# A change to a kernel

A Trainium2 kernel in Tile. Each change is traced through the code before it is run; then its result is given, and at the end why.

## The inputs

From the reference program:

~~~python
D_MODEL = 2048
BATCH = 1
SEQ = 256
DEPTH = 1
DEC_BATCH = 1
DEC_SEQ = 64
PAST_LEN = 128
CHUNK = 64
Q_BLOCK = 128
EPS = 1e-6
NEG = -1e30
N_BRANCH = 4
BRANCH_W = D_MODEL // 4
HEAD_D = 64
H_A = BRANCH_W // HEAD_D
H_B = BRANCH_W // HEAD_D
N_PREV_CHUNKS = 8
B_REACH = N_PREV_CHUNKS * CHUNK
REL_CLIP = 256
H_C = BRANCH_W // (2 * HEAD_D)
T5_BUCKETS = 32
T5_MAX_DIST = 512
H_D = BRANCH_W // HEAD_D
MLA_NOPE = 64
MLA_ROPE = 32
MLA_V = 64
Q_LORA = 3 * D_MODEL // 16
KV_LORA = D_MODEL // 16
ROPE_THETA = 10000.0
MLA_SCALE = (MLA_NOPE + MLA_ROPE) ** -0.5
IN_WIDTHS = (3 * BRANCH_W, 3 * BRANCH_W, 3 * BRANCH_W, Q_LORA + KV_LORA + MLA_ROPE,
             N_BRANCH * BRANCH_W, N_BRANCH * D_MODEL)
D_IN = sum(IN_WIDTHS)
SPLIT_POINTS = tuple(int(c) for c in np.cumsum(IN_WIDTHS)[:-1])
kernel_name = 'hybrid_streaming_encoder_step'
_first_inputs = setup_inputs
_narrow_inputs = setup_inputs
~~~

The reference program's inputs, by name, type and shape:

~~~text
x_prompt: float32 [1, 256, 2048]
x_sample: float32 [1, 64, 2048]
cache_sb_k: float32 [1, 1, 128, 8, 64]
cache_sb_v: float32 [1, 1, 128, 8, 64]
cache_band_k: float32 [1, 1, 128, 8, 64]
cache_band_v: float32 [1, 1, 128, 8, 64]
cache_diff_k: float32 [1, 1, 128, 4, 2, 64]
cache_diff_v: float32 [1, 1, 128, 4, 128]
cache_mla_ckv: float32 [1, 1, 128, 128]
cache_mla_krope: float32 [1, 1, 128, 32]
norm_pre: float32 [1, 2048]
norm_post: float32 [1, 2048]
w_in: float32 [1, 2048, 15392]
band_bias: float32 [1, 513, 8]
t5_table: float32 [32, 4]
diff_lambda: float32 [1, 4, 64]
diff_subln: float32 [1, 128]
mla_q_norm: float32 [1, 384]
mla_w_q_up: float32 [1, 384, 768]
mla_kv_norm: float32 [1, 128]
mla_w_kv_up: float32 [1, 128, 1024]
w_branch: float32 [1, 4, 512, 2048]
w_out: float32 [1, 2048, 2048]
~~~

## The kernel

This version passes the check below. Parts that the changes do not touch are left out, as marked.

~~~python
import math
from contextlib import ExitStack
import numpy as np
import concourse.bass as bass
import concourse.tile as tile
from concourse import mybir
from concourse._compat import with_exitstack
F32 = mybir.dt.float32
F32R = mybir.dt.float32r
AF = mybir.ActivationFunctionType
OP = mybir.AluOpType
AX = mybir.AxisListType
D = 2048
KC = D // 128
SP = 256
SS = 64
T = SP + SS
PAST = 128
EPS = 1e-6
NEG = -1e30
DIN = 15392
COL_A, COL_B, COL_C, COL_D, COL_G, COL_M = 0, 1536, 3072, 4608, 5152, 7200
MLA_SCALE = 96.0 ** -0.5
LAM_INIT = 0.8 - 0.6 * math.exp(-0.0)
NCP = 192
C_TRI, C_MD, C_MS, C_CS, C_OH = 0, 128, 384, 512, 832
NCE = 1216
def make_consts():
# ... lines 29 to 44 left out
    cq = np.concatenate([np.tile(cos, (8, 1)), np.tile(sin, (8, 1))], axis=1).astype(np.float32)
# ... lines 46 to 53 left out
def hybrid_streaming_kernel(ctx, tc, ins, outs):
    nc = tc.nc
    ctx.enter_context(tc.manual_schedule())
    PSUM = bass.MemoryType.PSUM
    def flat(ap, spec):
        return ap.rearrange(spec)
# ... lines 60 to 69 left out
    def rows(ap):
        names = "l b s" + "".join(" d%d" % i for i in range(len(ap.shape) - 3))
        tail = " ".join("d%d" % i for i in range(len(ap.shape) - 3))
        return ap.rearrange(f"{names} -> (l b s) ({tail})")
    O = {k: v if len(v.shape) == 2 else rows(v) for k, v in outs.items() if k not in ("xp", "xs")}
    CKT = {"A": ins["sb_k_t"], "B": ins["band_k_t"], "C": ins["diff_k_t"]}
    CV = {"A": rows(ins["cache_sb_v"]), "B": rows(ins["cache_band_v"]), "C": rows(ins["cache_diff_v"])}
    OUTK = {"A": "o_sb_k_t", "B": "o_band_k_t", "C": "o_diff_k_t"}
    OUTV = {"A": ("sb_v_p", "sb_v_s"), "B": ("band_v_p", "band_v_s"), "C": ("diff_v_p", "diff_v_s")}
    cpool = ctx.enter_context(tc.tile_pool(name="cpool", bufs=1))
    wpool = ctx.enter_context(tc.tile_pool(name="wpool", bufs=1))
    xpool = ctx.enter_context(tc.tile_pool(name="xpool", bufs=1))
    sgpool = ctx.enter_context(tc.tile_pool(name="sgpool", bufs=1))
    dpool = ctx.enter_context(tc.tile_pool(name="dpool", bufs=1, space=bass.MemoryType.DRAM))
    psm = ctx.enter_context(tc.tile_pool(name="psm", bufs=2, space=PSUM))
    psa = ctx.enter_context(tc.tile_pool(name="psa", bufs=4, space=PSUM))
    turn = [0]
    def new_pm():
        turn[0] ^= 1
        return psm.tile([128, 2, 512], F32, name="pm", tag=f"pm{turn[0]}", bufs=1)
    def spare_pm():
        return psm.tile([128, 2, 512], F32, name="sp", tag=f"pm{turn[0] ^ 1}", bufs=1)
    def att():
        return psa.tile([128, 512], F32, name="att", tag="att", bufs=4)
    ppool_ctx = ExitStack()
    ppool = ppool_ctx.enter_context(tc.tile_pool(name="ppool", bufs=1))
    xf = ppool.tile([128, KC, T + 1], F32, name="xf")
    xsq = ppool.tile([128, KC, T], F32, name="xsq")
    cp = cpool.tile([128, NCP], F32, name="cp")
    ident, sel = cp[:, 0:128], cp[:, 128:192]
    wkr = ppool.tile([128, KC, 32], F32, name="wkr")
    nrm = cpool.tile([128, 24], F32, name="nrm")
    npost = nrm[:, 0:16]
    def load_x(a, b, q=nc.sync, r=slice(0, 128)):
        q.dma_start(xf[r, a:b, :], ins["x_t"][r, a:b, :])
    eps = cpool.tile([128, 1], F32, name="eps")
    nc.gpsimd.memset(eps, EPS)
    warm = cpool.tile([128, 1], F32, name="warm")
    ones = cpool.tile([128, 128], F32, name="ones")
    nc.gpsimd.memset(ones, 1.0)
    spin = spare_pm()[:, 0]
    for _ in range(8):
        nc.tensor.matmul(spin[:, 0:128], ones, ones, start=True, stop=True)
    xhi = xpool.tile([128, KC, T], F32R, name="xhi", tag="xhi")
    xlo = xpool.tile([128, KC, T], F32R, name="xlo", tag="xlo")
    gate = xpool.tile([128, 4, 4, T], F32, name="gate", tag="gate")
    rstat = cpool.tile([128, 8], F32, name="rstat")
    rbc = cpool.tile([128, 2, T], F32, name="rbc")
    def rb(n, i=0, rows=slice(0, 128), cols=slice(0, T)):
        w = cols.stop - cols.start
        r = rbc[rows, i:i + 1, cols]
        return r[:, 0] if n == 1 else r.to_broadcast([rows.stop - rows.start, n, w])
    def scaled(out, ps, n, i=0, rows=slice(0, 128), cols=slice(0, T)):
        nc.vector.tensor_tensor(out, ps, rb(n, i, rows, cols), op=OP.mult)
    NRAW, NHL = 4, 4
    units = []
    def std_unit(src, kn, cols, mm, post=None):
        units.append(dict(src=src, kn=kn, cols=cols, mm=mm, post=post))
    def emit_load(u):
        load_part(nc.sync, u, 0, u["kn"])
    def load_part(q, u, k0, k1, c0=0, c1=None, r=slice(0, 128)):
        kn, c = u["kn"], u["cols"]
        if "raw" not in u:
            u["raw"] = wpool.tile([128, 1024], F32, name="raw", tag="raw", bufs=NRAW)
        raw = u["raw"][:, :kn * c].rearrange("p (k c) -> p k c", k=kn)
        src = u["src"].rearrange("(k p) c -> p k c", p=128)
        q.dma_start(raw[r, k0:k1, c0:c1], src[r, k0:k1, c0:c1])
    def hi_part(u, a, b):
        if "hi" not in u:
            u["hi"] = wpool.tile([128, 1024], F32R, name="whi", tag="whi", bufs=NHL)
            u["lo"] = wpool.tile([128, 1024], F32R, name="wlo", tag="wlo", bufs=NHL)
        nc.scalar.activation(u["hi"][:, a:b], u["raw"][:, a:b], AF.Copy)
    def lo_part(u, a, b):
        nc.vector.tensor_tensor(u["lo"][:, a:b], u["raw"][:, a:b], u["hi"][:, a:b].bitcast(F32), op=OP.subtract)
    def emit_split(u):
        n = u["kn"] * u["cols"]
        hi = wpool.tile([128, 1024], F32R, name="whi", tag="whi", bufs=NHL)
        raw = u["raw"][:, :n]
        lo = wpool.tile([128, 1024], F32R, name="wlo", tag="wlo", bufs=NHL)
        h, l = hi[:, :n], lo[:, :n]
        if u.get("perm"):
            raw = raw.rearrange("p (h t c) -> p t h c", t=2, c=64)
            h = h.rearrange("p (t h c) -> p t h c", t=2, c=64)
            l = l.rearrange("p (t h c) -> p t h c", t=2, c=64)
        nc.scalar.activation(h, raw, AF.Copy)
        nc.vector.tensor_tensor(l, raw, h.bitcast(F32), op=OP.subtract)
        u["hi"], u["lo"] = hi, lo
    def mm3(out, wh, wl, xh, xl, first, last):
        nc.tensor.matmul(out, wh, xh, start=first, stop=False)
        nc.tensor.matmul(out, wh, xl, start=False, stop=False)
        nc.tensor.matmul(out, wl, xh, start=False, stop=last)
    def group(wsrc, r0, c0, KN, xh, xl, post, x0=0, pers=4, cols=256):
        box = {}
        assert pers * cols == 1024
        def mk(j):
            def mm(u):
                if j == 0:
                    box["ps"] = new_pm()
                ps = box["ps"]
                h = u["hi"].rearrange("p (k c) -> p k c", c=cols)
                l = u["lo"].rearrange("p (k c) -> p k c", c=cols)
                for kk in range(pers):
                    k = j * pers + kk
                    for m in range(cols // 128):
                        mm3(ps[:, m, :T], h[:, kk, m * 128:(m + 1) * 128], l[:, kk, m * 128:(m + 1) * 128],
                            xh()[:, x0 + k, :], xl()[:, x0 + k, :], k == 0, k == KN - 1)
            return mm
        for j in range(KN // pers):
            last = j == KN // pers - 1
            std_unit(wsrc[r0 + j * pers * 128:r0 + (j + 1) * pers * 128, c0:c0 + cols], pers, cols, mk(j),
                     (lambda: post(box["ps"])) if last else None)
            units[-1]["left"] = KN // pers - 1 - j if j else 0
    XH, XL = (lambda: xhi), (lambda: xlo)
    def win(c0, post):
        group(w_in, 0, c0, KC, XH, XL, post)
    later = []
    slot = [0]
    def step(gens, active=None):
        for g in list(gens if active is None else gens[:active]):
            if g[1] > slot[0]:
                continue
            try:
                w = next(g[0])
                g[1] = slot[0] + (w or 1)
            except StopIteration:
                gens.remove(g)
    def spare_ok(most):
        return slot[0] >= len(units) or 0 < units[slot[0]].get("left", 0) <= most
    def pair(*gens):
        live = [dict(gen=g, due=0, bar=None) for g in gens]
# ... lines 200 to 221 left out
        def append(self, g):
            super().append([g, 0])
    light, heavy = Queue(), Queue()
    def defer(fn, n=2):
        later.append([slot[0] + n, fn])
    def run_background():
        for e in list(later):
            if e[0] <= slot[0]:
                later.remove(e)
                e[1]()
        step(light)
        if slot[0] >= M["last_q"]:
            step(heavy, 1)
    R = {}
    p1_ctx = ExitStack()
    def open_phase1():
        p1 = p1_ctx.enter_context(tc.tile_pool(name="p1", bufs=1))
        R["p1"] = p1
        ce = p1.tile([128, C_OH], F32, name="ce")
        nc.scalar.dma_start(ce, ins["ce"][:, 0:C_OH])
        oh = p1.tile([128, 384], F32, name="oh", tag="bp", bufs=2)
        nc.scalar.dma_start(oh, ins["ce"][:, C_OH:NCE])
        R["oh"] = oh
        R["ce"] = ce
        cq = p1.tile([128, 2, T], F32, name="cq", tag="vt", bufs=1)
        nc.scalar.dma_start(cq, ins["cq"].rearrange("p (o t) -> p o t", o=2))
        R["cq"] = cq
        R["trr"] = p1.tile([128, 256], F32R, name="trr")
        mdz = p1.tile([128, 256], F32, name="mdz")
        nc.gpsimd.memset(mdz, 0.0)
        nc.gpsimd.memset(mdz[0:64, 192:256], NEG)
        R["mdz"] = mdz
        sm = p1.tile([128, 64], F32, name="smallp")
        R["sm"] = sm
        nc.gpsimd.tensor_copy(sm[:, 0:5], nrm[:, 16:21])
        dl = ins["diff_lambda"].rearrange("l i d -> (l i d)")
        lv = p1.tile([128, 256], F32, name="lv", tag="lv")
        nc.scalar.dma_start(lv, bass.AP(tensor=dl.tensor, offset=dl.offset, ap=[[0, 128], [1, 256]]))
        R["lv"] = lv
        tab = p1.tile([128, 4], F32, name="tab")
        nc.gpsimd.memset(tab, 0.0)
        nc.scalar.dma_start(tab[0:32, :], ins["t5_table"])
        R["tab"] = tab
        scr = dpool.tile([128, 12, 384], F32, name="scr")
        R["scr"] = scr
        bb = ins["bb"]
        nc.scalar.dma_start(scr[:, 0:8, :], bass.AP(tensor=bb.tensor, offset=bb.offset,
                                                    ap=[[0, 128], [384, 8], [1, 384]]))
    def setup_small():
        yield 6
        sm, p1 = R["sm"], R["p1"]
        lv = R["lv"].rearrange("p (a b d) -> p a b d", a=2, b=2)
        pr = p1.tile([128, 2, 64], F32, name="lvp", tag="lvp")
        nc.vector.tensor_tensor(pr, lv[:, :, 0, :], lv[:, :, 1, :], op=OP.mult)
        nc.vector.tensor_reduce(sm[:, 8:10], pr, axis=AX.X, op=OP.add)
        nc.scalar.activation(sm[:, 10:12], sm[:, 8:10], AF.Exp)
        nc.vector.tensor_tensor(sm[:, 12:13], sm[:, 11:12], sm[:, 10:11], op=OP.subtract)
        nc.vector.tensor_scalar(sm[:, 13:14], sm[:, 12:13], -LAM_INIT, None, op0=OP.add)
        nc.vector.memset(sm[:, 14:15], 1.0)
        nc.vector.tensor_copy(sm[64:128, 14:15], sm[64:128, 13:14])
        nc.vector.tensor_scalar(sm[:, 15:16], sm[:, 4:5], 1.0 - LAM_INIT, None, op0=OP.mult)
        nc.scalar.activation(R["trr"][:, 0:128], R["ce"][:, C_TRI:C_TRI + 128], AF.Copy)
        nc.scalar.activation(R["trr"][:, 128:256], ones, AF.Copy)
        yield
        ps = att()
        nc.tensor.matmul(ps[0:4, :384], R["tab"], R["oh"], start=True, stop=True)
        t5 = p1.tile([4, 384], F32, name="t5", tag="t0", bufs=2)
        nc.vector.tensor_copy(t5, ps[0:4, :384])
        t5d = dpool.tile([4, 384], F32, name="t5d")
        nc.gpsimd.dma_start(t5d, t5)
        t = t5d[0]
        nc.gpsimd.dma_start(R["scr"][:, 8:12, :], bass.AP(tensor=t.tensor, offset=t.offset,
                                                          ap=[[0, 128], [384, 4], [1, 384]]))
    def toeplitz(dst, h, c0, n, r=128):
        s = R["scr"][0, h]
        nc.gpsimd.dma_start(dst, bass.AP(tensor=s.tensor, offset=s.offset + 127 + c0,
                                         ap=[[12 * 384 - 1, r], [1, n]]))
    def load_bias(heads):
        p1 = R["p1"]
        bp = p1.tile([128, 2, 256], F32, name="bp", tag="bp", bufs=2)
        bs = p1.tile([128, 192], F32, name="bs", tag="bs", bufs=2)
# ... lines 303 to 311 left out
    def copy_on(i, out, in_):
        if i % 2 == 0:
            nc.vector.tensor_copy(out, in_)
        else:
            nc.scalar.activation(out, in_, AF.Copy)
    def qblk(q, p):
        return q[:, p, 256:384]
    def softmax_front(S, SSp, bias, bsamp, scale, z, mx, st):
        for j in range(2):
            b = bias[j]
            nc.vector.tensor_tensor_reduce(z[:, j * 384:j * 384 + 128], S[j][:, 0:128], b[:, 128:256], scale, -3e38,
                                           OP.add, OP.max, mx[:, 2 * j:2 * j + 1])
            nc.vector.tensor_tensor_reduce(z[:, j * 384 + 128:j * 384 + 384], S[j][:, 128:384], b, scale, -3e38,
                                           OP.add, OP.max, mx[:, 2 * j + 1:2 * j + 2])
        SSp, zs = SSp
        nc.vector.tensor_tensor_reduce(zs, SSp, bsamp, scale, -3e38, OP.add, OP.max, mx[:, 4:5])
        nc.vector.tensor_scalar(mx[:, 5:10], mx[:, 0:5], -1.0, None, op0=OP.mult)
        for c, (a, b) in enumerate(BLK):
            nc.scalar.activation(z[:, a:b], z[:, a:b], AF.Exp, bias=mx[:, 5 + c:6 + c], accum_out=st[:, c:c + 1])
    BLK = ((0, 128), (128, 384), (384, 512), (512, 768), (768, 960))
    def pv64(z, v, vc, n, p):
        o = att()
        for blk, (a, b), first in ((0, (0, 256), True), (1, (128, 256), False), (2, (256, 320), True),
                                   (3, (256, 320), False)):
            for j in range(2):
                nc.tensor.matmul(o[64 * j:64 * j + 64, a:b], v[:, blk, vc + 64 * j:vc + 64 * j + 64], z[j][blk],
                                 start=first, stop=not first)
        put(n, p, o[:, :T])
    done = {}
    def put(n, m, o):
        if done.get(("g", n, m)):
            nc.vector.tensor_tensor(gate[:, n, m, :], o, gate[:, n, m, :], op=OP.mult)
        else:
            nc.scalar.activation(gate[:, n, m, :], o, AF.Copy)
        done[("o", n, m)] = True
    def gate_post(n, m0):
        def post(ps):
            s = R["p1"].tile([128, 2, T], F32, name="sg1", tag="vt", bufs=1)
# ... lines 350 to 367 left out
    def transposes_pt(z, p):
        p1 = R["p1"]
        zt = p1.tile([128, 1024], F32, name="zt", tag="t1", bufs=2)
# ... lines 371 to 374 left out
        else:
            tps = [att(), att()]
            ts = att()[:, 0:256].rearrange("p (a c) -> p a c", a=2)
        for j, tp in enumerate(tps):
            for b in range(3):
                nc.tensor.transpose(tp[:, b * 128:(b + 1) * 128], z[:, j * 384 + b * 128:j * 384 + (b + 1) * 128], ident)
        nc.tensor.transpose(ts[:, 0], z[:, 832:960], ident)
        nc.tensor.transpose(ts[:, 1], z[:, 768:896], ident)
        for j, tp in enumerate(tps):
            copy_on(j, zt[:, j * 384:(j + 1) * 384], tp[:, :384])
        copy_on(1, zt[:, 768:1024].rearrange("p (a c) -> p a c", a=2), ts)
        return zt
    def attn_softmax(kind, n, hf, p, q, k, v, bias_heads=None):
        p1 = R["p1"]
        if kind == "D":
            yield 2
        if bias_heads is not None:
            bp, bsamp = load_bias(bias_heads)
            bias = [bp[:, 0], bp[:, 1 if len(bias_heads) > 1 else 0]]
        else:
            bias = [R["mdz"]] * 2
            bsamp = R["mdz"][:, 0:192]
        z = p1.tile([128, 1024], F32, name="z", tag="t0", bufs=2)
        mx = p1.tile([128, 16], F32, name="mx", tag="mx", bufs=4)
        st = p1.tile([128, 16], F32, name="st", tag="st", bufs=4)
        yield 0, 1
        if p == 0:
            sp = spare_pm()
            S = [sp[:, 0], sp[:, 1]]
        else:
            S = [att(), att()]
        if kind == "D":
            for j in range(2):
                qh = q[:, 2 * p + j, :]
                nc.tensor.matmul(S[j][:, 0:128], qh[:, 0:128], k[:, j, 0:128], start=True, stop=True)
                nc.tensor.matmul(S[j][:, 128:384], qh[:, 128:256], k[:, j, 0:256], start=True, stop=True)
            scale = MLA_SCALE
        else:
            for a, n_k in ((0, 128), (128, 256)):
                for j in range(2):
                    r = slice(64 * j, 64 * j + 64)
                    nc.tensor.matmul(S[j][:, a:a + n_k], q[r, p, a:a + 128], k[r, p, 0:n_k], start=True, stop=True)
            scale = 1.0
        yield 0, 0
# ... lines 419 to 455 left out
        zt = p1.tile([128, 1024], F32, name="zt", tag="t1", bufs=2)
# ... lines 457 to 471 left out
        oc = p1.tile([128, 2, T], F32, name="oc", tag="t2", bufs=2)
# ... lines 473 to 479 left out
    def rnorm(r, sq, n):
        ps = att()
        nc.tensor.matmul(ps[:, :T], ones, sq, start=True, stop=True)
        nc.scalar.activation(r, ps[:, :T], AF.Sqrt, bias=eps, scale=1.0 / n)
        nc.vector.reciprocal(r, r)
    def rnorm_front(sq, n):
        ps = att()
        rs = R["p1"].tile([128, 8], F32, name="rs", tag="rs", bufs=4)
        for t, a in enumerate((0, 128, 192)):
            nc.tensor.matmul(ps[:, 2 * t:2 * t + 2], sq[:, a:a + 128], ones[:, 0:2], start=True, stop=True)
        nc.scalar.activation(rs[:, 0:6], ps[:, 0:6], AF.Sqrt, bias=eps, scale=1.0 / n)
        nc.vector.reciprocal(rs[:, 0:6], rs[:, 0:6])
        return rs
    def rnorm_back(rs):
        ps = att()
        for t, a in enumerate((0, 128, 192)):
            nc.tensor.transpose(ps[:, a:a + 128], rs[:, 2 * t:2 * t + 1].to_broadcast([128, 128]), ident)
        return ps[:, :T]
    def attn_stick(n, hf, p, q, k, v):
        p1 = R["p1"]
        t0 = p1.tile([128, 1024], F32, name="a0", tag="t0", bufs=2)
        t1 = p1.tile([128, 1024], F32, name="a1", tag="t1", bufs=2)
        t2 = p1.tile([128, 1024], F32, name="a2", tag="t2", bufs=2)
        yield 0, 1
        if p == 0:
            sp = spare_pm()
            S = [sp[:, 0], sp[:, 1], sp[:, :, 384:512]]
        else:
            S = [att(), att(), None]
        for kb, a, b in ((0, 0, 256), (128, 256, 384)):
            for j in range(2):
                r = slice(64 * j, 64 * j + 64)
                nc.tensor.matmul(S[j][:, a:b], k[r, p, kb:kb + 128], q[r, p, kb:256], start=True, stop=True)
        yield 0, 0
        if p:
            S[2] = att()[:, 0:256].rearrange("p (a c) -> p a c", a=2)
        nc.tensor.matmul(S[2][:, 0], k[:, p, 256:384], qblk(q, p), start=True, stop=True)
        nc.tensor.matmul(S[2][:, 1], k[:, p, 320:448], qblk(q, p), start=True, stop=True)
        def into(t):
            pr = t[:, 0:768].rearrange("p (b j c) -> p j b c", b=3, j=2)
            return [(pr[:, j], S[j][:, 0:384].rearrange("p (b c) -> p b c", b=3)) for j in range(2)] + [
                (t[:, 768:1024].rearrange("p (a c) -> p a c", a=2), S[2])]
        for (o2, s), (o1, _) in zip(into(t2), into(t1)):
            nc.scalar.activation(o2, s, AF.Relu)
            nc.scalar.activation(o1, s, AF.Relu, scale=-1.0)
        yield 1
        nc.vector.tensor_tensor(t0, t1, t2, op=OP.add)
        nc.scalar.preload_act_table_set("natural_log_exp_and_others")
        nc.scalar.activation(t0, t0, AF.Exp, scale=-1.0)
        nc.scalar.activation(t0, t0, AF.Ln, bias=1.0)
        yield 3
        nc.vector.tensor_tensor(t2, t2, t0, op=OP.add)
        nc.vector.tensor_tensor(t1, t1, t0, op=OP.add)
        def mask(t):
            md = R["ce"][:, C_MD:C_MD + 384]
            for a, b in ((0, 256), (512, 896)):
                nc.vector.tensor_tensor(t[:, a:b], t[:, a:b], md[:, 0:b - a], op=OP.mult)
        mask(t2)
        yield 1
        while M.get("split"):
            yield 1
        M["split"] = True
        parts = ((0, 512), (512, 1024))
        hl = [[sgpool.tile([128, b - a], F32R, name=nm, tag="sg", bufs=4) for a, b in parts] for nm in ("lh", "ll")]
        for h, (a, b) in zip(hl[0], parts):
            nc.scalar.activation(h, t2[:, a:b], AF.Copy)
        yield 1
        for h, l, (a, b) in zip(*hl, parts):
            nc.vector.tensor_tensor(l, t2[:, a:b], h.bitcast(F32), op=OP.subtract)
        yield 2
        L = [att(), att()]
        tri, one = R["trr"][:, 0:128], R["trr"][:, 128:256]
        for g in range(2):
            for i, h in enumerate(hl):
                nc.tensor.matmul(L[g], tri, h[g], start=i == 0, stop=False)
        for i, h in enumerate(hl):
            nc.tensor.matmul(L[0][:, 256:512], one, h[1][:, 0:256], start=False, stop=i == 1)
            nc.tensor.matmul(L[1][:, 384:512], one, h[1][:, 256:384], start=False, stop=i == 1)
        M["split"] = False
        for s, (a, b) in zip(L, parts):
            nc.vector.tensor_tensor(t1[:, a:b], t1[:, a:b], s, op=OP.add)
        nc.scalar.activation(t1, t1, AF.Exp, scale=-1.0)
        yield 3
        mask(t1)
        yield 2, 0
        both = t1[:, 0:512].rearrange("p (b j c) -> p j b c", b=2, j=2)
        pv64([(both[:, j], t1[:, 512 + 128 * j:640 + 128 * j], t1[:, 896 + 64 * j:960 + 64 * j],
               t1[:, 768 + 64 * j:832 + 64 * j]) for j in range(2)], v, p * 128, n, 2 * hf + p)
    def half_branch(kind, n, hf, col):
        H = {}
        def post_q(ps):
            p1 = R["p1"]
            q = p1.tile([128, 2, 384], F32, name="q", tag="q", bufs=3)
            scaled(q[:, :, 0:256], ps[:, :, 0:256], 2, 1, cols=slice(0, 256))
            for j in range(2):
                mine, other = slice(64 * j, 64 * j + 64), slice(64 - 64 * j, 128 - 64 * j)
                to = slice(256 + 64 * j, 320 + 64 * j)
                nc.gpsimd.memset(q[other, :, to], 0.0)
                scaled(q[mine, :, to], ps[mine, :, 256:320], 2, 1, mine, slice(256, 320))
            H["q"] = q
        def post_k(ps):
            p1 = R["p1"]
            k = p1.tile([128, 2, 448], F32, name="k", tag="k", bufs=5)
            H["k"] = k
            scaled(k[:, :, 0:320], ps[:, :, :T], 2)
            f = slice(hf * 256, hf * 256 + 256)
            nc.gpsimd.dma_start(k[:, :, 320:448], CKT[kind][f, :].rearrange("(a p) t -> p a t", p=128))
            defer(lambda: nc.sync.dma_start(O[OUTK[kind]][f, :].rearrange("(a p) t -> p a t", p=128), k[:, :, 0:320]))
        def post_v(ps):
            p1 = R["p1"]
            vt = p1.tile([128, 2, T], F32, name="vt", tag="vt", bufs=1)
            nc.scalar.activation(vt, ps[:, :, :T], AF.Copy)
            v = p1.tile([128, 4, 256], F32, name="v", tag="v", bufs=3)
            H["v"] = v
            nc.gpsimd.memset(v[64:128, 3, :], 0.0)
            nc.gpsimd.dma_start(v[:, 2, :], CV[kind][:, hf * 256:hf * 256 + 256])
            light.append(v_prep(vt))
        def v_prep(vt):
            v = H["v"]
            yield 2
            tp = att()
            for b in range(2):
                for p in range(2):
                    nc.tensor.transpose(tp[:, b * 256 + p * 128:b * 256 + p * 128 + 128], vt[:, p, b * 128:(b + 1) * 128],
                                        ident)
            ts = att()
            for p in range(2):
                nc.tensor.transpose(ts[0:64, p * 128:(p + 1) * 128], vt[:, p, 256:320], ident)
            for b in range(2):
                nc.scalar.activation(v[:, b, :], tp[:, b * 256:(b + 1) * 256], AF.Copy, scale=rstat[:, 2 * b:2 * b + 1])
            nc.scalar.activation(v[0:64, 3, :], ts[0:64, 0:256], AF.Copy, scale=rstat[0:64, 4:5])
            c0 = hf * 256
            def store():
                nc.sync.dma_start(O[OUTV[kind][0]][:, c0:c0 + 256].rearrange("(t p) c -> p t c", p=128), v[:, 0:2, :])
                r0 = 64 if kind == "B" else 0
                nc.sync.dma_start(O[OUTV[kind][1]][r0:r0 + 64, c0:c0 + 256], v[0:64, 3, :])
            defer(store)
            if kind == "A":
                gens = [attn_stick(n, hf, p, H["q"], H["k"], v) for p in range(2)]
            else:
                heads = [[4 * hf + 2 * p, 4 * hf + 2 * p + 1] if kind == "B" else [8 + 2 * hf + p] for p in range(2)]
                gens = [attn_softmax(kind, n, hf, p, H["q"], H["k"], v, heads[p]) for p in range(2)]
            heavy.append(pair(*gens))
        return [lambda: win(col + hf * 256, post_q), lambda: win(col + 512 + hf * 256, post_k),
                lambda: win(col + 1024 + hf * 256, post_v)]
    M = {}
    def post_d1(ps):
        p1 = R["p1"]
        M["qd"] = p1.tile([128, 3, T], F32, name="qd", tag="t0", bufs=2)
        M["kvd"] = p1.tile([128, 3, T], F32, name="kvd", tag="t1", bufs=2)
        scaled(M["kvd"][:, 0, :], ps[1][:, :T], 1)
        scaled(M["qd"][:, 2, :], ps[0][:, :T], 1)
        nc.scalar.activation(M["kvd"][:, 1, :], M["kvd"][:, 0, :], AF.Square)
        M["pc"] = p1.tile([128, 128], F32, name="pc", tag="pc")
        nc.gpsimd.dma_start(M["pc"], ins["ckv_t"])
        M["kr"] = sgpool.tile([96, 448], F32, name="kr", tag="sg", bufs=4)
        nc.gpsimd.dma_start(M["kr"][64:96, T:448], ins["krope_t"])
        light.append(kv_norm())
    def kv_norm():
        p1 = R["p1"]
# ... lines 640 to 645 left out
        M["ch"] = sgpool.tile([128, 448], F32R, name="ch", tag="sg", bufs=4)
        M["cl"] = sgpool.tile([128, 448], F32R, name="cl", tag="sg", bufs=4)
# ... lines 648 to 652 left out
    def post_d0(ps):
        p1 = R["p1"]
        qd = M["qd"]
        scaled(qd[:, 0:2, :], ps[:, :, :T], 2)
        sq = p1.tile([128, 3, T], F32, name="sq", tag="t2", bufs=2)
        nc.scalar.activation(sq, qd, AF.Square)
        for k in (1, 2):
            nc.gpsimd.tensor_tensor(sq[:, 0, :], sq[:, 0, :], sq[:, k, :], op=OP.add)
        M["sq"] = sq
        light.append(q_norm())
    def q_norm():
        p1 = R["p1"]
# ... lines 665 to 669 left out
        M["qh"] = p1.tile([128, 3, T], F32R, name="qh", tag="t1", bufs=2)
        M["ql"] = p1.tile([128, 3, T], F32R, name="ql", tag="t2", bufs=2)
# ... lines 672 to 676 left out
    def krope_mm():
        M["krp"] = att()
        for k in range(KC):
            c = slice(32 * (k % 4), 32 * (k % 4) + 32)
            nc.tensor.matmul(M["krp"][c, :T], wkr[:, k, :], xf[:, k, :T], start=k < 4, stop=k >= KC - 4)
    def krope():
        p1, ce, kr = R["p1"], R["ce"], M["kr"]
        ka = p1.tile([128, 2, T], F32, name="ka", tag="t0", bufs=2)
# ... lines 685 to 692 left out
        kz = p1.tile([128, 2, 448], F32, name="kz", tag="t2", bufs=2)
# ... lines 694 to 700 left out
    def kv_unit(hf):
        def mm(u):
            p1 = R["p1"]
            h, l = u["hi"], u["lo"]
            ch, cl = M["ch"], M["cl"]
            ps = new_pm()
            for i in range(2):
                a = i * 128
                mm3(ps[:, i, :448], h[:, a:a + 128], l[:, a:a + 128], ch, cl, True, True)
            v = p1.tile([128, 4, 256], F32, name="v", tag="v", bufs=3)
            M["v", hf] = v
            nc.gpsimd.memset(v[64:128, 3, :], 0.0)
            pv = [att(), att()]
            TT = ((0, 128, 0), (128, 128, 1), (320, 128, 2), (256, 64, 3))
            for t, (a, n, blk) in enumerate(TT):
                mm3(pv[t // 2][:n, (t % 2) * 256:(t % 2) * 256 + 256], ch[:, a:a + n], cl[:, a:a + n], h[:, 256:512],
                    l[:, 256:512], True, True)
            nc.scalar.activation(v[:, 0:2, :], pv[0].rearrange("p (a c) -> p a c", a=2), AF.Copy)
            for i in range(2):
                k = p1.tile([128, 2, 448], F32, name="kd", tag="k", bufs=5)
                M["k", 2 * hf + i] = k
                nc.vector.tensor_copy(k[0:64, 0, :], ps[0:64, i, :448])
                nc.scalar.activation(k[0:64, 1, :], ps[64:128, i, :448], AF.Copy)
            nc.vector.tensor_copy(v[:, 2, :], pv[1][:, 0:256])
            nc.vector.tensor_copy(v[0:64, 3, :], pv[1][0:64, 256:512])
            for i in range(2):
                nc.vector.tensor_copy(M["k", 2 * hf + i][64:128], M["kz"][64:128])
        units.append(dict(src=w_kvup[:, hf * 512:(hf + 1) * 512], kn=1, cols=512, mm=mm, post=None, perm=True))
    def q_unit(u0):
        box = {}
        def mm(u):
            h = u["hi"][:, :768].rearrange("p (k c) -> p k c", c=256)
            l = u["lo"][:, :768].rearrange("p (k c) -> p k c", c=256)
            ps = new_pm()
            box["ps"] = ps
            for j in range(2):
                for k in range(3):
                    mm3(ps[:, j, :T], h[:, k, j * 128:(j + 1) * 128], l[:, k, j * 128:(j + 1) * 128],
                        M["qh"][:, k, :], M["ql"][:, k, :], k == 0, k == 2)
        def post_rope():
            p1, ps = R["p1"], box["ps"]
            cos, sin = R["cq"][:, 0, :], R["cq"][:, 1, :]
            x1, x2 = ps[:, 0, :T], ps[:, 1, :T]
            t = p1.tile([128, 3, T], F32, name="rq", tag="t0", bufs=2)
            nc.vector.tensor_tensor(t[:, 0, :], x1, cos, op=OP.mult)
            nc.vector.tensor_tensor(t[:, 2, :], x2, sin, op=OP.mult)
            nc.vector.tensor_tensor(t[:, 0, :], t[:, 0, :], t[:, 2, :], op=OP.subtract)
            nc.vector.tensor_tensor(t[:, 1, :], x2, cos, op=OP.mult)
            nc.vector.tensor_tensor(t[:, 2, :], x1, sin, op=OP.mult)
            nc.vector.tensor_tensor(t[:, 1, :], t[:, 1, :], t[:, 2, :], op=OP.add)
            for g in range(2):
                q = p1.tile([128, 4, T], F32, name="qm", tag="q", bufs=3)
                M["q", g] = q
                for i in range(2):
                    m = 32 * (2 * g + i)
                    for o in range(2):
                        nc.gpsimd.tensor_copy(q[64 + 32 * o:96 + 32 * o, 2 * i:2 * i + 2, :],
                                              t[m:m + 32, o:o + 1, :].to_broadcast([32, 2, T]))
        def post_nope():
            ps, g = box["ps"], u0 - 1
            q = M["q", g]
            for j in range(2):
                nc.scalar.activation(q[0:64, j:4:2, :], ps[64 * j:64 * j + 64, :, :T], AF.Copy)
            heavy.append(pair(*(attn_softmax("D", 3, g, p % 2, q, M["k", p], M["v", g])
                                for p in (2 * g, 2 * g + 1))))
        units.append(dict(src=w_qup[:, u0 * 256:(u0 + 1) * 256], kn=3, cols=256, mm=mm,
                          post=post_nope if u0 else post_rope))
    def d_units():
        box = []
        def mk(j):
            def mm(u):
# ... lines 772 to 775 left out
                for kk in range(2):
# ... lines 777 to 784 left out
                    for i, m in todo:
                        w, x = wx[i]
                        nc.tensor.matmul((box[0][:, m] if m < 2 else box[1][m - 2])[:, :T], w[:, kk, m * 128:(m + 1) * 128], x[:, k, :],
                                         start=k == 0 and i == 0, stop=k == KC - 1 and i == 2)
                if j == 7:
                    krope_mm()
            return mm
        def post():
            post_d1(box[1])
            post_d0(box[0])
            light.append(krope())
        for j in range(8):
            std_unit(w_in[j * 256:(j + 1) * 256, COL_D:COL_D + 512], 2, 512, mk(j), post if j == 7 else None)
    d_units()
    def gates(n, m):
        win(COL_G + n * 512 + m * 256, gate_post(n, 2 * m))
    aq, ak, av = half_branch("A", 0, 0, COL_A)
    aq()
    ak()
    kv_unit(0)
    kv_unit(1)
    q_unit(0)
    av()
    q_unit(1)
    gates(3, 0)
    q_unit(2)
    M["last_q"] = len(units)
    for n, m in ((3, 1), (0, 0), (0, 1)):
        gates(n, m)
    for f in (half_branch("A", 0, 1, COL_A) + half_branch("B", 1, 0, COL_B) + half_branch("B", 1, 1, COL_B) +
              half_branch("C", 2, 0, COL_C)):
        f()
    gates(1, 0)
    for f in half_branch("C", 2, 1, COL_C):
        f()
    gates(1, 1)
    for m in range(2):
        gates(2, m)
    n_phase1 = len(units)
    P2 = {}
    p2_ctx = ExitStack()
    SG = {}
    def merge_post(n):
        def post(ps):
            s = sgpool.tile([128, 2, T], F32, name="sg", tag="sg", bufs=4)
            scaled(s, ps[:, :, :T], 2)
            nc.scalar.activation(s, s, AF.Sigmoid)
            SG[n] = s
        return post
    def open_phase2():
        while light or heavy or later:
            slot[0] += 1
            run_background()
        p1_ctx.close()
        pool = p2_ctx.enter_context(tc.tile_pool(name="p2", bufs=1))
        P2["ghi"] = pool.tile([128, 16, T], F32R, name="ghi")
        P2["glo"] = pool.tile([128, 16, T], F32R, name="glo")
        P2["yhi"] = pool.tile([128, 16, T], F32R, name="yhi")
        P2["ylo"] = pool.tile([128, 16, T], F32R, name="ylo")
        P2["pool"] = pool
    def split_gated(n):
        def fn():
            g = gate[:, n]
            h, l = P2["ghi"][:, 4 * n:4 * n + 4, :], P2["glo"][:, 4 * n:4 * n + 4, :]
            for m in range(4):
                nc.scalar.activation(h[:, m], g[:, m], AF.Copy)
                nc.vector.tensor_tensor(l[:, m], g[:, m], h[:, m].bitcast(F32), op=OP.subtract)
        return fn
    def branch_post(i, n, dp):
        def post(ps):
            if "scr" not in P2:
                P2["scr"] = xpool.tile([128, 4936], F32, name="scr2", tag="gate")
                P2["n"] = 0
            scr = P2["scr"]
            def part(c):
                return scr[:, 2048 + c * 640:2688 + c * 640].rearrange("p (a t) -> p a t", a=2)
# ... lines 861 to 874 left out
    GH, GL = (lambda: P2["ghi"]), (lambda: P2["glo"])
# ... lines 876 to 878 left out
        def branch(i, n):
            group(w_br, n * 512, dp * 256, 4, GH, GL, branch_post(i, n, dp), x0=4 * n)
# ... lines 881 to 892 left out
    E = {}
    def open_phase3():
        ytp = xpool.tile([128, 2, D], F32, name="ytp", tag="xhi")
        xrp = xpool.tile([128, 2, D], F32, name="xrp", tag="xlo")
# ... lines 897 to 905 left out
        npb = P2["pool"].tile([128, 256], F32, name="npb")
# ... lines 907 to 911 left out
    def out_post(e, n):
        def post(ps):
            sq = P2["scr"][:, 2048 + (e // 2 % 2) * 640:2688 + (e // 2 % 2) * 640].rearrange("p (a t) -> p a t", a=2)
            yg = sgpool.tile([128, 2, T], F32, name="yg", tag="sg", bufs=4)
            nc.scalar.activation(sq, ps[:, 0:n, :T], AF.Square)
            for i in range(n):
                nc.scalar.activation(yg[:, i, :], ps[:, i, :T], AF.Copy, scale=npost[:, e + i:e + i + 1])
            if e == 0:
                nc.vector.tensor_tensor(E["acc"], sq[:, 0, :], sq[:, 1, :], op=OP.add)
            else:
                for i in range(n):
                    nc.vector.tensor_tensor(E["acc"], E["acc"], sq[:, i, :], op=OP.add)
            if e == 12:
                nc.scalar.activation(E["fin"][:, 6:7], eps, AF.Sqrt)
                light.append(stat_acc())
            def tr():
                for t in range(2):
                    tp = att()
                    for i in range(n):
                        nc.tensor.transpose(tp[:, i * 128:(i + 1) * 128], yg[:, i, t * 128:(t + 1) * 128], ident)
                    nc.scalar.activation(E["y"][:, t, e * 128:(e + n) * 128], tp[:, 0:n * 128], AF.Copy)
                tp = att()
                for i in range(n):
                    nc.tensor.transpose(tp[0:64, i * 128:(i + 1) * 128], yg[:, i, 256:320], ident)
                r, c = (0, e) if e < 8 else (64, e - 8)
                nc.scalar.activation(E["ys"][r:r + 64, c * 128:(c + n) * 128], tp[0:64, 0:n * 128], AF.Copy)
            def gen():
                yield
                tr()
            light.append(gen())
        return post
    def stat_acc():
        yield 2
        ps = att()
        for t in range(2):
            nc.tensor.matmul(ps[:, 2 * t:2 * t + 2], E["acc"][:, t * 128:(t + 1) * 128], ones[:, 0:2],
                             start=True, stop=True)
        for h in range(2):
            nc.tensor.matmul(ps[64 * h:64 * h + 64, 4:6], E["acc"][:, 256:320], ones[:, 0:2], start=True, stop=True)
        nc.vector.tensor_scalar(E["fin"][:, 0:6], ps[:, 0:6], 1.0 / D, EPS, op0=OP.mult, op1=OP.add)
    def last_group(c0):
        us = []
        def tile_mm(t, j, ps):
            h, l = (us[j][k].rearrange("p (k c) -> p k c", c=256) for k in ("hi", "lo"))
            for kk in range(4):
                k = 4 * j + kk
                yh, yl = (P2["y" + n][:, k, 128 * t:128 * t + 128] if t < 2 else P2["g" + n][:, k, 0:128]
                          for n in ("hi", "lo"))
                nc.tensor.matmul(ps, yh, h[:, kk, :], start=k == 0, stop=False)
                nc.tensor.matmul(ps, yh, l[:, kk, :], start=False, stop=False)
                nc.tensor.matmul(ps, yl, h[:, kk, :], start=False, stop=k == KC - 1)
        def finish(t, ps):
            r, s = rstat[:, t:t + 1], rstat[:, 4 + t:5 + t]
            nc.scalar.activation(P2["scr"][:, 2048:2304], ps, AF.Square, accum_out=s)
            nc.scalar.activation(r, s, AF.Sqrt, bias=E["fin"][:, 2 * t:2 * t + 1], scale=1.0 / D)
            y, x = (E["y"][:, t], E["x"][:, t]) if t < 2 else (E["ys"], E["xs"])
            w = 0 if t < 2 else 64
            nc.vector.tensor_tensor(y[w:128, y.shape[1] - 256:], ps[w:128], E["npb"][w:128], op=OP.mult)
            nc.vector.reciprocal(r, r)
            for a in range(0, y.shape[1], 512):
                z = y[:, a:a + 512]
                nc.vector.scalar_tensor_tensor(z, z, r, x[:, a:a + 512], op0=OP.mult, op1=OP.add)
                if t < 2:
                    nc.sync.dma_start(o_xp[t * 128:(t + 1) * 128, a:a + 512], z)
                else:
                    for h, q in ((0, nc.sync), (1, nc.scalar)):
                        q.dma_start(o_xs[:, h * 1024 + a:h * 1024 + a + 512], z[64 * h:64 * h + 64])
        def new_ps():
            return new_pm()[:, 0, 0:256]
        def mk(j):
            def mm(u):
                us.append(u)
                if j == 0:
                    E["ps"] = new_ps()
                tile_mm(0, j, E["ps"])
            return mm
        def post():
            finish(0, E["ps"])
            for t in (1, 2):
                ps = new_ps()
                for j in range(4):
                    tile_mm(t, j, ps)
                finish(t, ps)
        for j in range(4):
            std_unit(w_out[j * 512:(j + 1) * 512, c0:c0 + 256], 4, 256, mk(j), post if j == 3 else None)
    YH, YL = (lambda: P2["yhi"]), (lambda: P2["ylo"])
    pre[len(units)] = [open_phase3]
    for g in range(7):
        group(w_out, 0, g * 256, KC, YH, YL, out_post(2 * g, 2))
    last_group(D - 256)
    FIRST = 8
    for q, r in ((nc.sync, slice(0, 64)), (nc.scalar, slice(64, 128))):
        load_x(0, 1, q, r)
        load_part(q, units[0], 0, 1, 0, 256, r)
    load_part(nc.sync, units[0], 0, 1, 256, 512)
    nc.scalar.activation(warm, eps, AF.Copy)
    def first_load(i):
        for k in (1,) if i == 0 else (0, 1) if i < 3 else ():
            load_x(2 * i + k, 2 * i + k + 1)
            load_part(nc.sync, units[i], k, k + 1)
        if i >= 3:
            load_x(2 * i, 2 * i + 2)
            emit_load(units[i])
    for i in range(NRAW):
        first_load(i)
    TN = ((0, 128), (1, 128), (2, 64))
    def x_hi(k):
        nc.scalar.activation(xhi[:, k, :], xf[:, k, :T], AF.Copy, scale=xf[:, k, T:T + 1])
    def x_lo(k):
        nc.vector.scalar_tensor_tensor(xlo[:, k, :], xf[:, k, :T], xf[:, k, T:T + 1], xhi[:, k, :].bitcast(F32),
                                       op0=OP.mult, op1=OP.subtract)
    def x_square(c):
        nc.scalar.activation(xsq[:, 4 * c:4 * c + 4, :], xf[:, 4 * c:4 * c + 4, :T], AF.Square)
    def x_sum(a, n, c):
        nc.vector.tensor_tensor(xsq[:, a:a + n, :], xsq[:, a:a + n, :], xsq[:, c:c + n, :], op=OP.add)
    def kr_scale():
        nc.vector.tensor_tensor(wkr, wkr, xf[:, :, T:T + 1].to_broadcast([128, KC, 32]), op=OP.mult)
    def x_rms():
        acc = xsq[:, 0, :]
        ps = M["rms"] = att()
        for t, n in TN:
            nc.tensor.matmul(ps[:n, 2 * t:2 * t + 2], acc[:, t * 128:t * 128 + n], ones[:, 0:2], start=True, stop=True)
        nc.scalar.activation(rstat[:, 0:4], ps[:, 0:4], AF.Sqrt, bias=eps, scale=1.0 / D)
        nc.scalar.activation(rstat[0:64, 4:6], ps[0:64, 4:6], AF.Sqrt, bias=eps[0:64], scale=1.0 / D)
        nc.vector.reciprocal(rstat[:, 0:4], rstat[:, 0:4])
        nc.vector.reciprocal(rstat[0:64, 4:6], rstat[0:64, 4:6])
    def x_rbc():
        tp = M["rms"][:, 64:64 + T]
        for t, n in TN:
            nc.tensor.transpose(tp[:, t * 128:t * 128 + n], rstat[:n, 2 * t:2 * t + 1].to_broadcast([n, 128]), ident[:n, :n])
        nc.scalar.activation(rbc[:, 0, :], tp, AF.Copy)
        nc.vector.tensor_scalar(rbc[:, 1, :], tp, 0.125, None, op0=OP.mult)
        ppool_ctx.close()
        open_phase1()
        light.append(setup_small())
        nc.gpsimd.dma_start(O["o_band_k_past"], rows(ins["cache_band_k"])[64:128, :])
        nc.gpsimd.dma_start(O["band_v_s"][0:64, :], CV["B"][64:128, :])
    early = {1: [lambda: x_square(0)],
             3: [lambda: x_square(1), lambda: x_sum(0, 4, 4)],
             4: [lambda: x_square(2), lambda: x_sum(0, 4, 8)],
             5: [lambda: x_square(3), lambda: x_sum(0, 4, 12)],
             6: [lambda: x_sum(0, 2, 2), lambda: x_sum(0, 1, 1), kr_scale]}
    late = {8: x_rbc}
    late_post = {7: 8}
    AHEAD = NHL - 1
    def first_split(i):
        u = units[i]
        for k in range(2):
            cuts = ((0, 256), (256, 512)) if i + k == 0 else ((0, 512),)
            x_hi(2 * i + k)
            for a, b in cuts:
                hi_part(u, 512 * k + a, 512 * k + b)
            x_lo(2 * i + k)
            for a, b in cuts:
                lo_part(u, 512 * k + a, 512 * k + b)
    for i in range(AHEAD):
        first_split(i)
        first_load(NRAW + i)
    for i, u in enumerate(units):
        slot[0] = i
        if FIRST <= i + NRAW - 1 < len(units):
            emit_load(units[i + NRAW - 1])
        for fn in pre.get(i, ()):
            fn()
        for fn in early.get(i, ()):
            fn()
        if i + AHEAD < FIRST:
# ... lines 1079 to 1090 left out
        for j, at in late_post.items():
# ... lines 1092 to 1096 left out
_INS = ["x_prompt", "x_sample", "cache_sb_v", "cache_band_k", "cache_band_v", "cache_diff_v",
        "w_in", "t5_table",
        "diff_lambda", "norm_post", "mla_w_kv_up", "w_branch", "w_out"]
_OUTS = [("xp", (1, SP, D)), ("xs", (1, SS, D)),
# ... lines 1101 to 1104 left out
def kernel(**inputs):
# ... lines 1106 to 1111 left out
    x_t = np.concatenate([np.concatenate([x_p, x_s]), np.asarray(inputs["norm_pre"])]).T
# ... lines 1113 to 1125 left out
    feed, ins, outs = {}, {}, {}
    for n, a in arrays.items():
        feed[f"in_{n}"] = a
        ins[n] = nc.dram_tensor(f"in_{n}", a.shape, mybir.dt.from_np(a.dtype), kind="ExternalInput").ap()
    for n, s in _OUTS:
        outs[n] = nc.dram_tensor(f"out_{n}", s, F32, kind="ExternalOutput").ap()
# ... lines 1132 to 1135 left out
    def token_major(a, shape):
        a = np.ascontiguousarray(a.T)
        return a[:SP].reshape(1, 1, SP, *shape), a[SP:].reshape(1, 1, SS, *shape)
# ... lines 1139 to 1147 left out
~~~

## The check

Each version is built for the chip and then run in the instruction-level simulator with its race detector on. The run must end, and the outputs must be finite and agree with the reference within bounds. A version can fail by a data race, a semaphore race, a deadlock, NaN or inf, wrong values, a read of memory that it has not written, or a refusal by the build. The simulator fills memory that was never written with NaN and refuses most reads of bytes that still belong to an earlier tile. Tile gives a tile its slot at its first write; tiles of one tag take their slots in the order in which the code first writes them, while other ready work may be reordered; a deadlock over slots is found when the kernel is built.

## Change 1, to the kernel above

~~~diff
--- before.py
+++ after.py
@@ -100,8 +100,8 @@
     wkr = ppool.tile([128, KC, 32], F32, name="wkr")
     nrm = cpool.tile([128, 24], F32, name="nrm")
     npost = nrm[:, 0:16]
-    def load_x(a, b, q=nc.sync, r=slice(0, 128)):
-        q.dma_start(xf[r, a:b, :], ins["x_t"][r, a:b, :])
+    def load_x(a, b):
+        nc.sync.dma_start(xf[:, a:b, :], ins["x_t"][:, a:b, :])
     eps = cpool.tile([128, 1], F32, name="eps")
     nc.gpsimd.memset(eps, EPS)
     warm = cpool.tile([128, 1], F32, name="warm")
@@ -127,13 +127,13 @@
         units.append(dict(src=src, kn=kn, cols=cols, mm=mm, post=post))
     def emit_load(u):
         load_part(nc.sync, u, 0, u["kn"])
-    def load_part(q, u, k0, k1, c0=0, c1=None, r=slice(0, 128)):
+    def load_part(q, u, k0, k1, c0=0, c1=None):
         kn, c = u["kn"], u["cols"]
         if "raw" not in u:
             u["raw"] = wpool.tile([128, 1024], F32, name="raw", tag="raw", bufs=NRAW)
         raw = u["raw"][:, :kn * c].rearrange("p (k c) -> p k c", k=kn)
         src = u["src"].rearrange("(k p) c -> p k c", p=128)
-        q.dma_start(raw[r, k0:k1, c0:c1], src[r, k0:k1, c0:c1])
+        q.dma_start(raw[:, k0:k1, c0:c1], src[:, k0:k1, c0:c1])
     def hi_part(u, a, b):
         if "hi" not in u:
             u["hi"] = wpool.tile([128, 1024], F32R, name="whi", tag="whi", bufs=NHL)
@@ -397,7 +397,7 @@
         z = p1.tile([128, 1024], F32, name="z", tag="t0", bufs=2)
         mx = p1.tile([128, 16], F32, name="mx", tag="mx", bufs=4)
         st = p1.tile([128, 16], F32, name="st", tag="st", bufs=4)
-        yield 0, 1
+        yield 0, 1 if kind == "C" else 2
         if p == 0:
             sp = spare_pm()
             S = [sp[:, 0], sp[:, 1]]
@@ -500,7 +500,7 @@
         t0 = p1.tile([128, 1024], F32, name="a0", tag="t0", bufs=2)
         t1 = p1.tile([128, 1024], F32, name="a1", tag="t1", bufs=2)
         t2 = p1.tile([128, 1024], F32, name="a2", tag="t2", bufs=2)
-        yield 0, 1
+        yield 0, 2
         if p == 0:
             sp = spare_pm()
             S = [sp[:, 0], sp[:, 1], sp[:, :, 384:512]]
@@ -546,7 +546,7 @@
         yield 1
         for h, l, (a, b) in zip(*hl, parts):
             nc.vector.tensor_tensor(l, t2[:, a:b], h.bitcast(F32), op=OP.subtract)
-        yield 2
+        yield 3
         L = [att(), att()]
         tri, one = R["trr"][:, 0:128], R["trr"][:, 128:256]
         for g in range(2):
@@ -802,14 +802,15 @@
     aq()
     ak()
     kv_unit(0)
+    av()
     kv_unit(1)
+    gates(3, 0)
     q_unit(0)
-    av()
+    gates(3, 1)
     q_unit(1)
-    gates(3, 0)
     q_unit(2)
     M["last_q"] = len(units)
-    for n, m in ((3, 1), (0, 0), (0, 1)):
+    for n, m in ((0, 0), (0, 1)):
         gates(n, m)
     for f in (half_branch("A", 0, 1, COL_A) + half_branch("B", 1, 0, COL_B) + half_branch("B", 1, 1, COL_B) +
               half_branch("C", 2, 0, COL_C)):
@@ -1000,10 +1001,9 @@
         group(w_out, 0, g * 256, KC, YH, YL, out_post(2 * g, 2))
     last_group(D - 256)
     FIRST = 8
-    for q, r in ((nc.sync, slice(0, 64)), (nc.scalar, slice(64, 128))):
-        load_x(0, 1, q, r)
-        load_part(q, units[0], 0, 1, 0, 256, r)
-    load_part(nc.sync, units[0], 0, 1, 256, 512)
+    load_part(nc.scalar, units[0], 0, 1, 0, 256)
+    load_x(0, 1)
+    load_part(nc.scalar, units[0], 0, 1, 256, 512)
     nc.scalar.activation(warm, eps, AF.Copy)
     def first_load(i):
         for k in (1,) if i == 0 else (0, 1) if i < 3 else ():
@@ -1022,10 +1022,13 @@
                                        op0=OP.mult, op1=OP.subtract)
     def x_square(c):
         nc.scalar.activation(xsq[:, 4 * c:4 * c + 4, :], xf[:, 4 * c:4 * c + 4, :T], AF.Square)
-    def x_sum(a, n, c):
-        nc.vector.tensor_tensor(xsq[:, a:a + n, :], xsq[:, a:a + n, :], xsq[:, c:c + n, :], op=OP.add)
+    def x_square_pool(c):
+        x = xf[:, 4 * c:4 * c + 4, :T]
+        nc.gpsimd.tensor_tensor(xsq[:, 4 * c:4 * c + 4, :], x, x, op=OP.mult)
+    def x_sum(a, n, c, on=nc.vector):
+        on.tensor_tensor(xsq[:, a:a + n, :], xsq[:, a:a + n, :], xsq[:, c:c + n, :], op=OP.add)
     def kr_scale():
-        nc.vector.tensor_tensor(wkr, wkr, xf[:, :, T:T + 1].to_broadcast([128, KC, 32]), op=OP.mult)
+        nc.gpsimd.tensor_tensor(wkr, wkr, xf[:, :, T:T + 1].to_broadcast([128, KC, 32]), op=OP.mult)
     def x_rms():
         acc = xsq[:, 0, :]
         ps = M["rms"] = att()
@@ -1046,11 +1049,12 @@
         light.append(setup_small())
         nc.gpsimd.dma_start(O["o_band_k_past"], rows(ins["cache_band_k"])[64:128, :])
         nc.gpsimd.dma_start(O["band_v_s"][0:64, :], CV["B"][64:128, :])
-    early = {1: [lambda: x_square(0)],
-             3: [lambda: x_square(1), lambda: x_sum(0, 4, 4)],
-             4: [lambda: x_square(2), lambda: x_sum(0, 4, 8)],
-             5: [lambda: x_square(3), lambda: x_sum(0, 4, 12)],
-             6: [lambda: x_sum(0, 2, 2), lambda: x_sum(0, 1, 1), kr_scale]}
+    early = {0: [lambda: x_square_pool(0)],
+             1: [lambda: x_square(1)] + [lambda n=n: x_sum(0, n, n, nc.gpsimd) for n in (4, 2, 1)],
+             3: [lambda: x_square(2)],
+             5: [lambda: x_square(3), lambda: x_sum(8, 4, 12)],
+             6: [lambda: x_sum(8, 2, 10), lambda: x_sum(8, 1, 9), lambda: x_sum(0, 1, 8)]}
+    early[4] = [kr_scale]
     late = {8: x_rbc}
     late_post = {7: 8}
     AHEAD = NHL - 1
~~~

### Trace

1. Hunks in the diff's order.
- `load_x`: the queue and row arguments go; `xf` is loaded over all 128 rows on sync.
- `load_part`: the row argument goes; tag `raw`.
- `attn_softmax`: the second value of the first yield becomes `1 if kind == "C" else 2`.
- `attn_stick`: first yield `0, 1` becomes `0, 2`; later `yield 2` becomes `yield 3` ahead of the `L` tiles (tags `att`, `sg`).
- Unit order: `av()` moves between `kv_unit(0)` and `kv_unit(1)`; `gates(3, 0)` and `gates(3, 1)` surround `q_unit(0)`. Tags `vt`, `v`, `k`, `q`, `pm0/pm1`, `raw`, `whi`, `wlo` are touched.
- First loads: k=0 of unit 0 goes in two column halves on the scalar queue, x chunk 0 on sync.
- `x_square_pool`, `x_sum(on=)`, and `kr_scale` on gpsimd: `xsq`, `xf`, `wkr`, all SBUF.
- `early` is rewritten with a new sum tree; `early[4]` is added.

2. First loads. Is any byte of chunk 0 missed? `load_part(nc.scalar, units[0], 0, 1, 0, 256)` and `..., 256, 512)` give columns 0:512 of k=0; `first_load(0)` gives k=1. `load_x(0, 1)` gives all rows of chunk 0. The `r` parameter has no printed caller left. Closed.

3. Sum of squares. Chunks 0-3 are squared by Pool at loop 0, and `x_square(1)` writes 4-7 at loop 1. The Pool sums then run n=4: 0-3 += 4-7; n=2: 0-1 += 2-3; n=1: 0 += 1. Did the `n=n` default bind each value? Yes, so 4, 2, 1 are used. `x_square(2)` writes 8-11 at loop 3 and `x_square(3)` 12-15 at loop 5. Then `x_sum(8, 4, 12)`, `(8, 2, 10)`, `(8, 1, 9)`, `(0, 1, 8)` follow. Chunk 0 holds all sixteen, which `acc = xsq[:, 0, :]` reads. Inputs and outputs are SBUF fp32, so Pool never touches PSUM. Each core handles its own partitions in these elementwise ops, and the dependencies are tracked by tile accesses. Closed.

4. `kr_scale` at loop 4 reads `xf[:, :, T:T + 1]` for all 16 chunks. Loads 0-3 and 4-6 are issued before the loop; load 7 (chunks 14-15) falls in the omitted part of the loop. That line is not shown; nothing is concluded. `wkr` is SBUF and the Pool multiply is legal.

5. Yield changes. `yield 0, 1 if kind == "C" else 2` parses as the pair (0, 1 or 2). How `pair` uses the second value is left out, so no finding rests on it.

6. Unit numbers. `d_units` makes 8 units (0-7). A `win` makes 16/4 = 4 units. New order: aq 8-11, ak 12-15, kv0 16, av 17-20, kv1 21, gates(3,0) 22-25, q0 26, gates(3,1) 27-30, q1 31, q2 32, `last_q` = 33. Before: kv0 16, kv1 17, q0 18, av 19-22, q1 23, gates(3,0) 24-27, q2 28.

7. Tags with counted slots. `v` (3): kv0, av, kv1 still make three. `k` (5): one A tile plus four `kd`. `q` (3): A's `q` plus two `qm`. No user of these exceeds its count before `last_q`. Closed on count.

8. Tag `vt` has `bufs=1`. Its users in the printed code:
- `cq = p1.tile([128, 2, T], F32, name="cq", tag="vt", bufs=1)`, written by DMA in `open_phase1`, called from `x_rbc` around unit 8.
- `vt` in `post_v`: `nc.scalar.activation(vt, ps[:, :, :T], AF.Copy)`.
- `s` in `gate_post`, name `sg1`.
The last printed reader of `cq` is `post_rope`, the post of `q_unit(0)`: `cos, sin = R["cq"][:, 0, :], R["cq"][:, 1, :]`, followed by four vector multiplies. In the base, q0 is unit 18 and av ends at 22, so every `cq` read precedes the write of `vt`. Now av ends at unit 20 and q0 is unit 26. Does `vt` get its slot while `cq` still has reads ahead?

9. A slot comes back only when all accessors of its tile have run. The activation into `vt` after unit 20 therefore needs the `cq` multiplies of unit 26. In code order those come later, so the write waits for work behind it. Could reordering rescue it, with unit 26 being issued early?

10. PSUM first. `new_pm` flips `turn` on each call: av's group takes bank pair X, kv1 takes Y, gates(3,0) takes X, q0 takes Y. No heavy work runs before `last_q`. gates(3,0)'s first matmul at unit 22 writes X, which must be released by av's `ps`. The reader of that `ps` is exactly the blocked activation into `vt`. So the matmuls of units 22-25 cannot run.

11. Weight slots next. `whi` and `wlo` have `NHL` = 4 slots, first written in unit order. Units 22, 23, 24, 25 fill the four, and none is released because their matmuls are blocked by X. Unit 26's split needs unit 22's slot. So q0's weights never exist, its matmuls into Y never run, and `post_rope` cannot read `cq`. The ring is closed: `vt` write -> `cq` release -> `post_rope` -> unit 26 matmul -> `whi` slot of unit 22 -> pair X -> `vt` write.

12. A second knot: `sg1` of gates(3,0) also precedes `post_rope` in tag `vt`, and its slot too would have to come after `cq`'s release. `tc.manual_schedule()` keeps VectorE's written order, `sg1`'s write ahead of `post_rope`'s multiplies, so it fails too, even were av kept where it was. The omitted lines of `gate_post` do not alter its allocation line, which is printed.

13. Could the omitted lines drop the need, for instance by copying `cq`? `post_rope` is printed whole and reads `R["cq"]` itself; `R["cq"] = cq` is the printed assignment. If slots were handed over without waiting the result would be a stale read, but the stated rules make a tile's write wait for its slot, so a cyclic wait is met first.

14. Weighing. The Pool squares, sums and new loads close. The move of `av()` and `gates(3, 0)` before `q_unit(0)` puts two new tiles of single-slot tag `vt` ahead of the last reads of `cq`. This holds on every schedule, since PSUM pair X and the four `whi` slots block any reordering. Forecast: a slot deadlock, reported while the kernel is built.

Verdict before the run: it deadlocks (chance of passing: 3 in 100).

### Result

The version deadlocked.

~~~text
DeadlockException: Deadlock detected!
Tile vt_998 (needed by I-999, InstActivation from kernel.py::591) is waiting for a slot of tag 'vt' (without tag= or offset=, a tile's tag is its name) of pool 'p1' (bufs=1); all of that tag's slots are held by cq_490.
Tile raw_1145 (needed by I-1146, InstDMACopy from kernel.py::136) is waiting for a slot of tag 'raw' (without tag= or offset=, a tile's tag is its name) of pool 'wpool' (bufs=4); all of that tag's slots are held by raw_1003, raw_1043, raw_1074, raw_1115.
Tile pm_1049 (needed by I-1050, InstMatmult from kernel.py::158) is waiting for a slot of tag 'pm1' of pool 'psm' (bufs=1); all of that tag's slots are held by pm_883.
If the tiles on a line above must be live at the same time, raise bufs= for their tag or give some of them another tag.
  line 1136, in kernel: with tile.TileContext(nc) as tc:
~~~

## Trying a fix

Steps 8 to 11 found it: vt_998 (I-999, line 591) is the `vt` of `post_v`, cq_490 holds the only `vt` slot, and pm_883 on `pm1` is the bank pair that I-1050 of `gates(3, 0)` needs. raw_1145 merely queues behind them.

~~~diff
--- before.py
+++ after.py
@@ -244,5 +244,5 @@
         R["oh"] = oh
         R["ce"] = ce
-        cq = p1.tile([128, 2, T], F32, name="cq", tag="vt", bufs=1)
+        cq = sgpool.tile([128, 2, T], F32, name="cq", tag="sg", bufs=4)
         nc.scalar.dma_start(cq, ins["cq"].rearrange("p (o t) -> p o t", o=2))
         R["cq"] = cq
~~~

The table leaves tag `vt`, so `post_v` and `sg1` no longer wait for `post_rope`. Tag `sg` then holds `cq`, `kr`, `ch` and `cl`, exactly four, at its existing 2560 bytes per slot. `lh` and `ll` come only after `last_q` = 33, past the rope at unit 26. A left-out `sg` user, or heavy work that now has one group of gates less before the next `v`, could show a second fault; both look unlikely. Chance of passing: 83 in 100.

The patched version passed the check.

The run confirms the patched order of slots: with `cq` in tag `sg`, the build ends and every check passes, though nothing was run on a chip. The patch cures the fault and keeps every hunk of the change. It gives up one `sg` slot until `post_rope` has read `cq`. Calling `q_unit(0)` ahead of `av()` would also put the reads of `cq` before the write of `vt`; that order was not run, and it takes back part of the new order. That no left-out line needs a further `sg` slot was a guess; no hunk was tested alone.

## Why change 1 failed

The rule comes from the stated slot behaviour and from the message: where all of a tag's slots are held, a tile's first write waits until a holder is released, and a holder is released only when all its accessors have run. In the passing kernel `q_unit(0)` was unit 18 and `av` ended at unit 22, so `cq` was read before `vt` was written; only that order protected the single slot.

On a chip. The build stops while the instructions are being ordered, so no program exists and nothing reaches a chip.

The trace in hindsight. Steps 8 to 10 decided it: one `vt` slot, `cq` read at unit 26, `vt` written after unit 20, pair X held. The message confirms the `vt` and `pm1` waits and their holders; the unit numbers come from the code.

Step 11 is likely false in its link: "Units 22, 23, 24, 25 fill the four". By the tile order, raw_1003, raw_1043, raw_1074 and raw_1115 are likely the loads of units 24 to 27, still held, so the split of unit 24 had not finished. The message names `raw`, not `whi`; the splits likely stand behind I-999 on ScalarE. Its conclusion that unit 26 cannot proceed stands. Step 14 leans on the same four `whi` slots for its words "on every schedule", which the run does not show.

Step 12's second knot (`sg1` before `post_rope`) was not run alone: with `av` after `q_unit(0)`, the pair X link of step 10 would not stand ahead of `q_unit(0)`, but `tc.manual_schedule()` would still keep `sg1`'s write on VectorE ahead of `post_rope`'s multiplies. The patched version lacks the knot, since `cq` left `vt`. Steps 4 and 5 left matters to omitted lines; the patched version passed with those hunks in place.

To carry over. When calls that build units are reordered, list every tile of each tag by first write and last read, including long-lived tables such as `cq` that share a tag. With n slots, compare each tile's first write with the last reads of the tiles that hold the n slots; with `bufs=1` that is the one tile before it. Where every holder still has reads that come later in the code, the write waits for work behind it, and it deadlocks if that work in turn waits for the write.
